# A change to a kernel

A Trainium2 kernel in Tile. Each change is traced through the code before it is run; then its result is given, and at the end why.

## The inputs

From the reference program:

~~~python
D_MODEL = 1024
BATCH = 1
SEQ = 512
DEPTH = 2
GRID_W = 64
CTX_LEN = 256
D_CONV = 512
CONV_K = 31
D_SSD = 512
SSD_HEADDIM = 64
SSD_HEADS = D_SSD // SSD_HEADDIM
SSD_GROUPS = 2
SSD_STATE = 128
SSD_CONV_K = 5
SSD_CHUNK = 128
D_BC = SSD_GROUPS * SSD_STATE
D_XBC = D_SSD + 2 * D_BC
D_MIX = D_CONV + D_SSD
D_IN = 2 * D_CONV + D_SSD + D_XBC + 2 * SSD_HEADS
MOE_GROUPS = 4
MOE_PER_GROUP = 4
N_EXPERTS = MOE_GROUPS * MOE_PER_GROUP
MOE_TOPK = 2
EXPERT_FF = 256
RMS_EPS = 1e-6
LN_EPS = 1e-5
kernel_name = "hymba_conformer_ssd_hmoe_prefix_dit"
_drawn_inputs = setup_inputs
def setup_inputs(seed: int = 0) -> dict:
    key = jax.random.key(seed)
    ks = iter(jax.random.split(key, 40))
    f32 = jnp.float32
    def nrm(shape, scale):
        return scale * jax.random.normal(next(ks), shape, f32)
    def gain(shape):
        return 1.0 + nrm(shape, 0.02)
    dt0 = jnp.exp(jax.random.uniform(next(ks), (DEPTH, 2, SSD_HEADS), f32,
                                     math.log(1e-3), math.log(1e-1)))
    return {
        "x": nrm((BATCH, SEQ, D_MODEL), 1.0),
        "c": nrm((BATCH, D_MODEL), 1.0),
        "ctx": nrm((BATCH, CTX_LEN, D_MODEL), 1.0),
        "c_ctx": nrm((D_MODEL,), 1.0),
        "w_ada": nrm((DEPTH, D_MODEL, 6 * D_MODEL), 0.5 * D_MODEL ** -0.5),
        "b_ada": nrm((DEPTH, 6 * D_MODEL), 0.02),
        "g_mix": gain((DEPTH, D_MODEL)),
        "g_ffn": gain((DEPTH, D_MODEL)),
        "w_in": nrm((DEPTH, D_MODEL, D_IN), D_MODEL ** -0.5),
        "conv_w": nrm((DEPTH, CONV_K, D_CONV), CONV_K ** -0.5),
        "conv_b": nrm((DEPTH, D_CONV), 0.02),
        "conv_ln_g": gain((DEPTH, D_CONV)),
        "conv_ln_b": nrm((DEPTH, D_CONV), 0.02),
        "ssd_conv_w": nrm((DEPTH, SSD_CONV_K, D_XBC), SSD_CONV_K ** -0.5),
        "ssd_conv_b": nrm((DEPTH, D_XBC), 0.02),
        "dt_bias": dt0 + jnp.log(-jnp.expm1(-dt0)),
        "a_log": jnp.log(jax.random.uniform(next(ks), (DEPTH, 2, SSD_HEADS), f32, 1.0, 16.0)),
        "d_skip": gain((DEPTH, SSD_HEADS)),
        "ssd_norm_g": gain((DEPTH, D_SSD)),
        "w_out": nrm((DEPTH, D_MIX, D_MODEL), D_MIX ** -0.5),
        "w_router_group": nrm((DEPTH, D_MODEL, MOE_GROUPS), D_MODEL ** -0.5),
        "b_router_group": nrm((DEPTH, MOE_GROUPS), 0.01),
        "w_router_expert": nrm((DEPTH, D_MODEL, N_EXPERTS), D_MODEL ** -0.5),
        "b_router_expert": nrm((DEPTH, N_EXPERTS), 0.01),
        "w_gate": nrm((DEPTH, N_EXPERTS, D_MODEL, EXPERT_FF), D_MODEL ** -0.5),
        "w_up": nrm((DEPTH, N_EXPERTS, D_MODEL, EXPERT_FF), D_MODEL ** -0.5),
        "w_down": nrm((DEPTH, N_EXPERTS, EXPERT_FF, D_MODEL), EXPERT_FF ** -0.5),
        "g_final": gain((D_MODEL,)),
    }
def setup_inputs(seed=0):
    import zlib
    import numpy as np
    out = dict(_drawn_inputs(seed))
    spreads = {}
    factors = {'ctx': 3.786,
     'c_ctx': 3.158,
     'g_mix': 3.989,
     'g_ffn': 3.431,
     'conv_b': 4.487,
     'conv_ln_g': 7.657,
     'conv_ln_b': 6.524,
     'ssd_conv_b': 4.738,
     'd_skip': 64.0,
     'ssd_norm_g': 6.37,
     'b_router_group': 8.0,
     'b_router_expert': 8.0,
     'g_final': 9.855}
    for name, (base, spread) in spreads.items():
        noise = np.random.default_rng([zlib.crc32(name.encode()), seed]).standard_normal(out[name].shape)
        drawn = base * np.exp(spread * noise) if base else spread * noise
        out[name] = jnp.asarray(drawn.astype(out[name].dtype))
    for name, factor in factors.items():
        out[name] = (out[name] * factor).astype(out[name].dtype)
    return out
~~~

## The kernel

This version passes the check below. Parts that the changes do not touch are left out, as marked.

~~~python
from contextlib import ExitStack
import concourse.bass as bass
import concourse.tile as tile
from concourse import mybir
from concourse.bass import ds
from concourse._compat import with_exitstack
F32 = mybir.dt.float32
F32R = mybir.dt.float32r
BF = mybir.dt.bfloat16
I32 = mybir.dt.int32
AF = mybir.ActivationFunctionType
OP = mybir.AluOpType
AX = mybir.AxisListType
PSUM = bass.MemoryType.PSUM
DRAM = bass.MemoryType.DRAM
P = 128
D = 1024
NL, NX = 512, 256
NT = NL + NX
K8 = 8
NE = 16
NH = 8
RMS_EPS = 1e-6
LN_EPS = 1e-5
EXTRA = (5, 1)
MAXOV = (11, 7)
def bcast(src, offset, ap):
    return bass.AP(tensor=src.tensor, offset=src.offset + offset, ap=ap)
@with_exitstack
def hybrid_kernel(ctx: ExitStack, tc: tile.TileContext, x, c, ctxt, c_ctx, w_ada, b_ada, g_mix, g_ffn,
# ... lines 31 to 35 left out
    V, G, S, T = nc.vector, nc.gpsimd, nc.scalar, nc.tensor
    const = ctx.enter_context(tc.tile_pool(name="const", bufs=1))
    main = ctx.enter_context(tc.tile_pool(name="main", bufs=1))
    sml = ctx.enter_context(tc.tile_pool(name="sml", bufs=2))
    psum = ctx.enter_context(tc.tile_pool(name="psum", bufs=2, space=PSUM))
    dram = ctx.enter_context(tc.tile_pool(name="dram", bufs=1, space=DRAM))
    def mm_tile():
        return psum.tile([P, 1024], F32, name="mm")
    def tp_tile():
        return psum.tile([P, 512], F32, name="tp")
    def sm_tile():
        return psum.tile([P, 512], F32, name="sm")
    def load_x():
        t = main.tile([P, 6, D], F32, name="bigA")
        nc.sync.dma_start(out=t[:, 0:4, :], in_=x[0].rearrange("(c p) d -> p c d", p=P))
        nc.sync.dma_start(out=t[:, 4:6, :], in_=ctxt[0].rearrange("(c p) d -> p c d", p=P))
        return t
    start_stack = ExitStack()
    startp = start_stack.enter_context(tc.tile_pool(name="startp", bufs=1))
    crow = startp.tile([16, P], F32, name="crow")
    nc.sync.dma_start(out=crow[0:8, :], in_=c[0].rearrange("(k p) -> k p", p=P))
    nc.sync.dma_start(out=crow[8:16, :], in_=c_ctx.rearrange("(k p) -> k p", p=P))
    X = load_x()
    prow = startp.tile([120, P], F32, name="prow")
# ... lines 60 to 62 left out
    cwrow = startp.tile([124, 2, P], F32, name="cwrow")
    G.dma_start(out=cwrow, in_=conv_w.rearrange("l t (k p) -> (t k) l p", p=P))
    dtb = const.tile([P, 2, 16], F32, name="dtb")
    G.dma_start(out=dtb.rearrange("p l e -> p (l e)"), in_=bcast(dt_bias, 0, [[0, P], [1, 32]]))
    alog = const.tile([P, 2, 16], F32, name="alog")
    G.dma_start(out=alog.rearrange("p l e -> p (l e)"), in_=bcast(a_log, 0, [[0, P], [1, 32]]))
    dsk = const.tile([P, 2, 8], F32, name="dsk")
    G.dma_start(out=dsk.rearrange("p l e -> p (l e)"), in_=bcast(d_skip, 0, [[0, P], [1, 16]]))
    rb = const.tile([P, 2, 20], F32, name="rb")
    G.dma_start(out=rb[:, :, 0:4], in_=bcast(b_rg, 0, [[0, P], [4, 2], [1, 4]]))
    G.dma_start(out=rb[:, :, 4:20], in_=bcast(b_re, 0, [[0, P], [16, 2], [1, 16]]))
    wr = const.tile([P, 2, K8, 32], F32, name="wr")
# ... lines 75 to 79 left out
    ones = const.tile([P, P], F32, name="ones")
    V.memset(ones, 1.0)
    inv512 = const.tile([P, P], F32, name="inv512")
    V.memset(inv512, 1.0 / 512.0)
    def tri(name, pat, cm, op, dt=F32):
        t = const.tile([P, P], dt, name=name)
        G.affine_select(out=t, in_=ones, pattern=[[pat, P]], compare_op=op, fill=0.0, base=0,
                        channel_multiplier=cm)
        return t
    ident = tri("ident", 1, -1, OP.is_equal)
    LE = tri("LE", 1, -1, OP.is_ge)
    GE = tri("GE", -1, 1, OP.is_ge)
    GT = tri("GT", -1, 1, OP.is_gt)
    LT = tri("LT", 1, -1, OP.is_gt)
    LTb = const.tile([P, P], BF, name="LTb")
    V.tensor_copy(LTb, LT)
    onesb = const.tile([P, P], BF, name="onesb")
    V.memset(onesb, 1.0)
    sel8 = const.tile([P, 4, 2], F32, name="sel8")
    G.affine_select(out=sel8, in_=ones[:, 0:8].rearrange("p (j s) -> p j s", s=2),
                    pattern=[[-32, 4], [-1, 2]], compare_op=OP.is_equal, fill=0.0, base=0,
                    channel_multiplier=1)
    selsum = const.tile([P, 20], F32, name="selsum")
    tmp4 = startp.tile([P, 4, 20], F32, name="tmp4")
    G.affine_select(out=tmp4, in_=ones[:, 0:80].rearrange("p (j s) -> p j s", s=20),
                    pattern=[[-32, 4], [-1, 20]], compare_op=OP.is_equal, fill=0.0, base=0,
                    channel_multiplier=1)
    V.tensor_reduce(selsum, tmp4.rearrange("p j s -> p s j"), axis=AX.X, op=OP.add)
    iota128 = const.tile([P, P], F32, name="iota128")
    G.iota(iota128, pattern=[[1, P]], base=0, channel_multiplier=0, allow_small_or_imprecise_dtypes=True)
    tokid = const.tile([P, 6], F32, name="tokid")
    G.iota(tokid, pattern=[[P, 6]], base=0, channel_multiplier=1, allow_small_or_imprecise_dtypes=True)
    base16 = const.tile([P, 16], F32, name="base16")
    G.iota(base16, pattern=[[P, 16]], base=0, channel_multiplier=0, allow_small_or_imprecise_dtypes=True)
    zrow = const.tile([P, 8], F32, name="zrow")
    V.memset(zrow, 0.0)
    mhalf = const.tile([P, 8], F32, name="mhalf")
    V.memset(mhalf, -0.5)
    def columns(rows, n, name, pool=const):
        ps = sm_tile()
        T.transpose(ps[:, :n], rows, ident[:n, :n])
        t = pool.tile([P, n], F32, name=name)
        V.tensor_copy(t, ps[:, :n])
        return t
# ... lines 124 to 126 left out
    csil = startp.tile([P, 16], F32, name="csil")
    S.activation(csil, ccol, AF.Silu)
    cstat = const.tile([P, K8, 16, 2], F32, name="cstat")
    V.tensor_copy(cstat, csil.rearrange("p (s k) -> p k s", s=2)[:, :, None, :].to_broadcast([P, K8, 16, 2]))
    start_stack.close()
    adad = {}
    adaT = {}
    def ada_steps(l, t):
        bt = main.tile([P, 512], F32, name="ad", bufs=3)
        nc.sync.dma_start(out=bt, in_=bcast(b_ada, l * 6144 + t * 2048, [[512, 4], [0, 32], [1, 512]]))
        gm = None
        if t != 1:
            gm = main.tile([P, 512], F32, name="ad", bufs=3)
# ... lines 140 to 144 left out
        ps = sm_tile()
        for k in range(K8):
            w = main.tile([P, 2048], F32, name="wraw", bufs=3)
            nc.sync.dma_start(out=w, in_=w_ada[l, k * P:(k + 1) * P, t * 2048:(t + 1) * 2048])
            for j in range(4):
                T.matmul(ps[32 * j:32 * j + 32, :], cstat[:, k].rearrange("p r s -> p (r s)"),
                         w[:, j * 512:(j + 1) * 512], start=(k == 0), stop=(k == K8 - 1))
            if k < K8 - 1:
                yield
        sb = bt
        V.tensor_add(sb, ps, bt)
        if gm is not None:
            V.tensor_mul(sb, sb, gm)
        if t == 0:
# ... lines 159 to 162 left out
            at = const.tile([P, 4, 4, 2], F32, name=f"adaT{l}")
            V.tensor_copy(at.rearrange("p c j s -> p (c j s)"), ps[:, 0:32])
            adaT[l] = at
        else:
            ad = dram.tile([P, 512], F32, name=f"ada{l}{t}")
            nc.scalar.dma_start(out=ad, in_=sb)
            adad[l, t] = ad
        yield
    queue = []
    def ada_fill(n):
        while n and queue:
            if next(queue[0], "end") == "end":
                queue.pop(0)
            else:
                n -= 1
    def shift1(l, k, s):
        return adaT[l][:, k % 4, k // 4, s:s + 1]
    def gain1(l, k, s):
        return adaT[l][:, k % 4, 2 + k // 4, s:s + 1]
    def row_bcast(l, *which):
        r = main.tile([P, 2, 2, 512], F32, name="wraw", bufs=3)
        for i, (t, jj, s) in enumerate(which):
            nc.sync.dma_start(out=r[:, i], in_=bcast(adad[l, t], (64 * jj + s) * 512,
                                                     [[0, P], [32 * 512, 2], [1, 512]]))
        return [r[:, i].rearrange("p h f -> p (h f)") for i in range(len(which))]
    def rstd_of(ss, n, width, eps):
        ms = sml.tile([P, 8], F32, name="ms")
        V.tensor_scalar(ms[:, :n], ss[:, :n], 1.0 / width, eps, op0=OP.mult, op1=OP.add)
        r = sml.tile([P, 8], F32, name="rstd")
        G.tensor_tensor(r[:, :n], ms[:, :n], mhalf[:, :n], op=OP.pow)
        return r
    streams = ((0, 4, 0, NL, 0), (4, 6, NL, NT, 1))
    def sumsq(src, ss, i):
        junk = main.tile([P, D], F32, name="t4", bufs=8)
        S.activation(junk, src, AF.Square, accum_out=ss[:, i:i + 1])
    def quarters():
        return [main.tile([P, 4, NT], F32R, name="Hq", bufs=4) for _ in range(4)]
    def modulate(src, n, hi, lo, scale, bias, mode):
        t = main.tile([P, 512], F32, name="t4", bufs=8)
        if mode == 0:
            V.tensor_scalar(t[:, :n], src, scale, bias, op0=OP.mult, op1=OP.add)
        else:
            S.activation(t[:, :n], src, AF.Identity, scale=scale, bias=bias)
        S.copy(hi, t[:, :n])
        (G if mode == 2 else V).tensor_sub(lo, t[:, :n], hi)
    def norm_in(l, X):
        ss = sml.tile([P, 8], F32, name="ss")
# ... lines 210 to 216 left out
        if l == 0:
            st = ExitStack()
            raw = st.enter_context(tc.tile_pool(name="rawp", bufs=1)).tile([P, K8, NT], F32, name="raw")
            for c0, c1, t0, t1, s in streams:
                for k in range(K8):
                    ps = tp_tile()
                    for i in range(c0, c1):
                        T.transpose(ps[:, (i - c0) * P:(i - c0 + 1) * P], X[:, i, k * P:(k + 1) * P], ident)
# ... lines 225 to 227 left out
        q = quarters()
        hh, hl = q[0:2], q[2:4]
        for c0, c1, t0, t1, s in streams if l else ((0, 0, 0, NT, 0),):
            for k in range(K8):
                for d0, d1, s in ((t0, t1, s),) if l else ((0, NL, 0), (NL, NT, 1)):
                    n = d1 - d0
                    if raw is None:
                        src = tp_tile()[:, :n]
                        for i in range(c0, c1):
                            T.transpose(src[:, (i - c0) * P:(i - c0 + 1) * P], X[:, i, k * P:(k + 1) * P], ident)
                        mode = k % 2
                    else:
                        src = raw[:, k, d0:d1]
                        mode = 2 if s else 0
                    modulate(src, n, hh[k // 4][:, k % 4, d0:d1], hl[k // 4][:, k % 4, d0:d1],
                             gain1(l, k, s), shift1(l, k, s), mode)
        if raw is not None:
            st.close()
        return (lambda k, a, b: hh[k // 4][:, k % 4, a:b]), (lambda k, a, b: hl[k // 4][:, k % 4, a:b])
    def load_w(src, c0, n, extra=None):
        kper = 8 if n == P else 4
        w = n + (0 if extra is None else 16)
        ts = []
        for k0 in range(0, K8, kper):
            t = main.tile([P, kper, w], F32, name="wp", bufs=2)
            r = src[k0 * P:(k0 + kper) * P]
            nc.sync.dma_start(out=t[:, :, :n], in_=r[:, c0:c0 + n].rearrange("(k p) n -> p k n", p=P))
            if extra is not None:
                nc.sync.dma_start(out=t[:, :, n:w],
                                  in_=r[:, extra:extra + 16].rearrange("(k p) n -> p k n", p=P))
            ts.append(t)
        return ts
    def split_w(raw, eng):
        parts = []
        kper = K8 // len(raw)
        for t in raw:
            hi = main.tile([P, kper, t.shape[2]], F32R, name="t4", bufs=8)
            lo = main.tile([P, kper, t.shape[2]], F32R, name="t4", bufs=8)
            S.copy(hi, t)
            eng.tensor_sub(lo, t, hi)
            parts.append((hi, lo))
        return [(lambda k, a, b, q=q: parts[k // kper][q][:, k % kper, a:b]) for q in range(2)]
    def weights(reqs, eng):
        raw = [load_w(*reqs[0])]
        nxt = None
        for i in range(len(reqs)):
            cur = nxt if nxt is not None else split_w(raw.pop(0), eng)
            nxt = None
            if i + 1 < len(reqs):
                raw.append(load_w(*reqs[i + 1]))
                nxt = split_w(raw.pop(0), eng)
            yield cur
    def mm3(dst, k, lh, ll, rh, rl):
        T.matmul(dst, lh, rh, start=(k == 0), stop=False)
        T.matmul(dst, lh, rl, start=False, stop=False)
        T.matmul(dst, ll, rh, start=False, stop=(k == K8 - 1))
    for l in range(2):
        last = l == 1
        hh, hl = norm_in(l, X)
        if l == 0:
            queue.extend(ada_steps(*lt) for lt in ((0, 1), (0, 2), (1, 0), (1, 1), (1, 2)))
        if stop == "norm":
            return
        mix_stack = ExitStack()
        mixp = mix_stack.enter_context(tc.tile_pool(name=f"mix{l}", bufs=1))
        xz = main.tile([P, 2, 6, 512], F32, name="bigA")
        xs, zs = xz[:, 0], xz[:, 1]
        BT = mixp.tile([P, 2, NT], F32, name="BT")
        CT = mixp.tile([P, 2, NT], F32, name="CT")
        vt = [mixp.tile([P, NT], F32, name=f"v{i}") for i in range(4)]
        def proj_T(wh, wl, full):
            ps = mm_tile()
            for k in range(K8):
                for t0, t1 in ((0, NL), (NL, NT))[:2 if full else 1]:
                    mm3(ps[:, t0:t1], k, wh(k, 0, P), wl(k, 0, P),
                        hh(k, t0, t1), hl(k, t0, t1))
            return ps
        ng = NL if last else NT
        wi = w_in[l]
        reqs = []
        for i in range(4):
            reqs += [(wi, 512 + P * i, P), (wi, P * i, P)]
        reqs += [(wi, 1024, 256, 2560), (wi, 1280, 256)]
        reqs += [(wi, 1536 + P * ct, P) for ct in range(8)]
        stream = weights(reqs, G)
        for i in range(4):
            wh, wl = next(stream)
            ps = proj_T(wh, wl, not last)
            S.activation(vt[i][:, :ng], ps[:, :ng], AF.Sigmoid)
            ada_fill(1)
            wh, wl = next(stream)
            ps = proj_T(wh, wl, not last)
            V.tensor_mul(vt[i][:, :ng], ps[:, :ng], vt[i][:, :ng])
            ada_fill(2)
        dtr = mixp.tile([P, 2, 6, 8], F32, name="dtr")
        for half in range(2):
            n = 272 if half == 0 else 256
            wh, wl = next(stream)
            for i in range(6):
                if last and i >= 4 and half == 1:
                    continue
                only_dt = last and i >= 4
                a = 256 if only_dt else 0
                ps = tp_tile()
                for k in range(K8):
                    mm3(ps[:, a:n], k, hh(k, i * P, (i + 1) * P), hl(k, i * P, (i + 1) * P),
                        wh(k, a, n), wl(k, a, n))
                if not only_dt:
                    S.activation(zs[:, i, half * 256:half * 256 + 256], ps[:, 0:256], AF.Silu)
                if half == 0:
                    V.tensor_add(dtr[:, :, i, :], ps[:, 256:272].rearrange("p (d h) -> p d h", d=2),
                                 dtb[:, l].rearrange("p (d h) -> p d h", d=2))
            ada_fill(3)
        nch = 6
        dts = mixp.tile([P, 2, 6, 8], F32, name="dts")
        dA = mixp.tile([P, 2, 6, 8], F32, name="dA")
        f96 = lambda t: t.rearrange("p d c h -> p (d c h)")
        u = sml.tile([P, 96], F32, name="sp_u")
        den = sml.tile([P, 96], F32, name="sp_d")
        V.tensor_scalar(den, f96(dtr), -1.0, None, op0=OP.mult)
        V.tensor_tensor(den, den, f96(dtr), op=OP.min)
        S.activation(u, den, AF.Exp)
        V.tensor_scalar(den, u, 2.0, None, op0=OP.add)
        V.reciprocal(den, den)
        V.tensor_mul(u, u, den)
        s2 = sml.tile([P, 96], F32, name="sp_s")
        V.tensor_mul(s2, u, u)
        hn = sml.tile([P, 96], F32, name="sp_h")
        V.tensor_scalar(hn, s2, 2.0 / 17.0, 2.0 / 15.0, op0=OP.mult, op1=OP.add)
        for d in (13, 11, 9, 7, 5, 3, 1):
            V.tensor_mul(hn, hn, s2)
            V.tensor_scalar(hn, hn, 2.0 / d, None, op0=OP.add)
        V.tensor_mul(hn, hn, u)
        V.scalar_tensor_tensor(f96(dts), f96(dtr), 0.0, hn, op0=OP.max, op1=OP.add)
        av = sml.tile([P, 16], F32, name="av")
        S.activation(av, alog[:, l], AF.Exp)
        V.tensor_scalar(av, av, -1.0, None, op0=OP.mult)
        V.tensor_mul(dA, dts, av.rearrange("p (d h) -> p d h", d=2)[:, :, None, :].to_broadcast([P, 2, 6, 8]))
        ps = sm_tile()
        dAf, dAb = dA[:, 0].rearrange("p c h -> p (c h)"), dA[:, 1].rearrange("p c h -> p (c h)")
        for a, b, m, r in ((0, 48, LE, dAf), (48, 96, GE, dAb), (96, 144, GT, dAf), (144, 192, LT, dAb),
                           (192, 288, ones, f96(dA))):
            T.matmul(ps[:, a:b], m, r, start=True, stop=True)
        ex = mixp.tile([P, 3, 2, 6, 8], F32, name="ex")
        S.activation(ex.rearrange("p q d c h -> p (q d c h)"), ps[:, :288], AF.Exp)
        V.tensor_mul(ex[:, 1], ex[:, 1], dts)
        def t2_tile():
            return mixp.tile([P, 512], F32, name="t2", bufs=5)
        def hbc(t, d, c, n):
            return t[:, d, c, :, None].to_broadcast([P, NH, n])
        def hview(t):
            return t.rearrange("p (h q) -> p h q", h=NH)
        for ct in range(8):
            wh, wl = next(stream)
            full = not (last and ct >= 6)
            ps = proj_T(wh, wl, full)
            xpt = main.tile([P, 776], F32, name="t4", bufs=8)
            for a, b in ((0, 2), (514, 518), (774, 776)):
                G.memset(xpt[:, a:b], 0.0)
            S.copy(xpt[:, 2:514], ps[:, 0:512])
            n = 512
            if full:
                S.copy(xpt[:, 518:774], ps[:, 512:768])
                n = 772
            xa = main.tile([P, 772], F32, name="t4", bufs=8)
            for tap in range(5):
                col = pcol[:, 40 + (l * 5 + tap) * 8 + ct:41 + (l * 5 + tap) * 8 + ct]
                if tap == 0:
                    V.tensor_scalar(xa[:, :n], xpt[:, 0:n], col, None, op0=OP.mult)
                else:
                    V.scalar_tensor_tensor(xa[:, :n], xpt[:, tap:tap + n], col, xa[:, :n],
                                           op0=OP.mult, op1=OP.add)
            bcol = pcol[:, 24 + l * 8 + ct:25 + l * 8 + ct]
            segs = ((0, 512, 0), (512, 768, 516))[:2 if full else 1]
            for t0, t1, a0 in segs:
                if ct < 4:
                    dst = xa[:, a0:a0 + t1 - t0]
                elif ct < 6:
                    dst = BT[:, ct - 4, t0:t1]
                else:
                    dst = CT[:, ct - 6, t0:t1]
                S.activation(dst, xa[:, a0:a0 + t1 - t0], AF.Silu, bias=bcol)
                if ct < 4:
                    pt = tp_tile()
                    nch = (t1 - t0) // P
                    for q in range(nch):
                        T.transpose(pt[:, q * P:(q + 1) * P], dst[:, q * P:(q + 1) * P], ident)
                    c0 = t0 // P
                    S.copy(xs[:, c0:c0 + nch, ct * P:(ct + 1) * P],
                           pt[:, :nch * P].rearrange("p (c f) -> p c f", f=P))
            ada_fill(1 + ct % 2)
        def tapc(k, ct):
            return cwcol[l][:, k * 4 + ct:k * 4 + ct + 1]
        acc = mixp.tile([P, 4, NT], F32, name="acc")
        def conv_lat(ct, eng):
            src, dst = vt[ct], acc[:, ct]
            eng.tensor_scalar(dst[:, :NL], src[:, :NL], tapc(15, ct), None, op0=OP.mult)
            s3 = src[:, :NL].rearrange("p (r w) -> p r w", w=64)
            d3 = dst[:, :NL].rearrange("p (r w) -> p r w", w=64)
            for k in range(31):
                o = k - 15
                if o == 0:
                    continue
                a0, a1 = max(0, -o), 64 - max(0, o)
                if ct < 2:
                    da, sa = d3[:, :, a0:a1], s3[:, :, a0 + o:a1 + o]
                else:
                    if abs(o) >= 8:
                        continue
                    b0, b1 = max(0, -o), 8 - max(0, o)
                    da, sa = dst[:, b0 * 64:b1 * 64], src[:, (b0 + o) * 64:(b1 + o) * 64]
                eng.scalar_tensor_tensor(da, sa, tapc(k, ct), da, op0=OP.mult, op1=OP.add)
        def conv_ctx(ct, eng):
            src, dst = vt[ct], acc[:, ct]
            eng.tensor_scalar(dst[:, NL:NT], src[:, NL:NT], tapc(15, ct), None, op0=OP.mult)
            for k in range(31):
                o = k - 15
                if o == 0:
                    continue
                a0, a1 = NL + max(0, -o), NT - max(0, o)
                eng.scalar_tensor_tensor(dst[:, a0:a1], src[:, a0 + o:a1 + o], tapc(k, ct), dst[:, a0:a1],
                                         op0=OP.mult, op1=OP.add)
        for ct in range(4):
            conv_lat(ct, V)
            if not last:
                conv_ctx(ct, V)
        nt_chunks = ng // P
        for ct in range(4):
            V.tensor_scalar(acc[:, ct, :ng], acc[:, ct, :ng], pcol[:, 4 * l + ct:4 * l + ct + 1], None, op0=OP.add)
        sq = mixp.tile([P, NT], F32, name="v0")
        G.tensor_add(sq[:, :ng], acc[:, 0, :ng], acc[:, 1, :ng])
        G.tensor_add(sq[:, :ng], sq[:, :ng], acc[:, 2, :ng])
        G.tensor_add(sq[:, :ng], sq[:, :ng], acc[:, 3, :ng])
        pm = mm_tile()
        for t0, t1 in ((0, NL), (NL, NT))[:1 if last else 2]:
            T.matmul(pm[:, t0:t1], inv512, sq[:, t0:t1], start=True, stop=True)
        V.tensor_tensor(acc[:, :, :ng], acc[:, :, :ng], pm[:, None, :ng].to_broadcast([P, 4, ng]), op=OP.subtract)
        sq2 = [mixp.tile([P, NT], F32, name=f"v{i}") for i in range(4)]
        for ct in range(4):
            S.activation(sq2[ct][:, :ng], acc[:, ct, :ng], AF.Square)
        for ct in (1, 2, 3):
            G.tensor_add(sq2[0][:, :ng], sq2[0][:, :ng], sq2[ct][:, :ng])
        ps = sm_tile()
        for i in range(nt_chunks):
            T.matmul(ps[:, i:i + 1], sq2[0][:, i * P:(i + 1) * P], ones[:, 0:1], start=True, stop=True)
        r = rstd_of(ps, nt_chunks, 512.0, LN_EPS)
        pr = mm_tile()
        for i in range(nt_chunks):
            T.matmul(pr[:, i * P:(i + 1) * P], r[:, i:i + 1].to_broadcast([P, P]), ident, start=True, stop=True)
        V.tensor_mul(acc[:, :, :ng], acc[:, :, :ng], pr[:, None, :ng].to_broadcast([P, 4, ng]))
        for ct in range(4):
            S.activation(acc[:, ct, :ng], acc[:, ct, :ng], AF.Silu, scale=pcol[:, 8 + 4 * l + ct:9 + 4 * l + ct],
                         bias=pcol[:, 16 + 4 * l + ct:17 + 4 * l + ct])
        sng = main.tile([P, 512], F32, name="ad", bufs=3)
        nc.sync.dma_start(out=sng, in_=bcast(ssd_norm_g, l * 512, [[0, P], [1, 512]]))
        Sq = [main.tile([P, 3, 2, 512], F32, name="Hq", bufs=4) for _ in range(2)]
        St = {4: Sq[0][:, 0], 5: Sq[0][:, 1], 0: Sq[0][:, 2], 3: Sq[1][:, 0], 2: Sq[1][:, 1], 1: Sq[1][:, 2]}
        v4 = lambda t: t.rearrange("p d (h q) -> p d h q", h=NH)
        both = lambda t, c, n: t[:, :, c, :, None].to_broadcast([P, 2, NH, n])
        for c in (4, 5, 0, 3, 1, 2):
            xw = main.tile([P, 2, 512], F32, name="t4", bufs=8)
            G.tensor_mul(v4(xw), hview(xs[:, c, :])[:, None].to_broadcast([P, 2, NH, 64]), both(ex[:, 1], c, 64))
            pt = tp_tile()
            for g in range(2):
                T.transpose(pt[:, g * P:(g + 1) * P], BT[:, g, c * P:(c + 1) * P], ident)
            Bt = t2_tile()
            V.tensor_copy(Bt[:, :256], pt[:, :256])
            ps = mm_tile()
            for d in range(2):
                if (d, c) in ((0, 3), (1, 0)):
                    continue
                for g in range(2):
                    T.matmul(ps[:, d * 512 + g * 256:d * 512 + (g + 1) * 256], Bt[:, g * P:(g + 1) * P],
                             xw[:, d, g * 256:(g + 1) * 256], start=True, stop=True)
            d0, d1 = (1, 2) if c == 3 else (0, 1) if c == 0 else (0, 2)
            S.copy(St[c][:, d0:d1].rearrange("p d f -> p (d f)"), ps[:, d0 * 512:d1 * 512])
        chain = ((4, 5, 0, 1, 2), (5, 4, 3, 2, 1))
        for i in range(1, 5):
            for d in range(2):
                c0, c1 = chain[d][i - 1], chain[d][i]
                t = t2_tile()
                V.tensor_mul(hview(t), hview(St[c0][:, d]), hbc(ex[:, 2], d, c1, 64))
                V.tensor_add(St[c1][:, d], St[c1][:, d], t)
        prev = ({5: 4, 0: 5, 1: 0, 2: 1, 3: 2}, {4: 5, 3: 4, 2: 3, 1: 2, 0: 1})
        def prep(c):
            Vf = main.tile([P, NH, P], F32, name="t4", bufs=8)
            Vb = main.tile([P, NH, P], F32, name="t4", bufs=8)
            G.affine_select(out=Vf, in_=hbc(dA, 0, c, P), pattern=[[0, NH], [1, P]],
                            compare_op=OP.is_ge, fill=0.0, base=0, channel_multiplier=-1)
            G.affine_select(out=Vb, in_=hbc(dA, 1, c, P), pattern=[[0, NH], [-1, P]],
                            compare_op=OP.is_ge, fill=0.0, base=0, channel_multiplier=1)
            ps = mm_tile()
            for h in range(2):
                d = ps[:, h * 512:(h + 1) * 512].rearrange("p (h q) -> p h q", q=P)
                T.matmul(d, GT, Vf[:, 4 * h:4 * h + 4, :], start=True, stop=False)
                T.matmul(d, LT, Vb[:, 4 * h:4 * h + 4, :], start=False, stop=True)
            E = main.tile([P, NH, P], F32, name="t4", bufs=8)
            S.activation(E.rearrange("p h q -> p (h q)"), ps, AF.Exp)
            Kf = main.tile([P, NH, P], F32, name="t4", bufs=8)
            Kb = main.tile([P, NH, P], F32, name="t4", bufs=8)
            G.affine_select(out=Kf, in_=hbc(dts, 0, c, P), pattern=[[0, NH], [1, P]],
                            compare_op=OP.is_ge, fill=0.0, base=0, channel_multiplier=-1)
            G.affine_select(out=Kb, in_=hbc(dts, 1, c, P), pattern=[[0, NH], [-1, P]],
                            compare_op=OP.is_ge, fill=0.0, base=0, channel_multiplier=1)
            V.tensor_add(Kf, Kf, Kb)
            V.tensor_mul(E, E, Kf)
            return E
        def fin(c, E):
            Y = t2_tile()
            G.tensor_mul(hview(Y), hview(xs[:, c, :]), dsk[:, l, :, None].to_broadcast([P, NH, 64]))
            dirs = [d for d in range(2) if c in prev[d]]
            pf = mm_tile()
            for d in dirs:
                H = St[prev[d][c]][:, d]
                for g in range(2):
                    T.matmul(pf[:, d * 512 + g * 256:d * 512 + (g + 1) * 256], CT[:, g, c * P:(c + 1) * P],
                             H[:, g * 256:(g + 1) * 256], start=True, stop=True)
            for i, d in enumerate(dirs):
                t = t2_tile()
                V.tensor_mul(hview(t), hview(pf[:, d * 512:(d + 1) * 512]), hbc(ex[:, 0], d, c, 64))
                (V if i else G).tensor_add(Y, Y, t)
            pq = sm_tile()
            for g in range(2):
                T.matmul(pq[:, g * P:(g + 1) * P], BT[:, g, c * P:(c + 1) * P], CT[:, g, c * P:(c + 1) * P],
                         start=True, stop=True)
            V.tensor_mul(E.rearrange("p (g h) q -> p g h q", g=2), E.rearrange("p (g h) q -> p g h q", g=2),
                         pq[:, :256].rearrange("p (g q) -> p g q", g=2)[:, :, None, :].to_broadcast([P, 2, 4, P]))
            py = sm_tile()
            for h in range(NH):
                T.matmul(py[:, h * 64:(h + 1) * 64], E[:, h, :], xs[:, c, h * 64:(h + 1) * 64],
                         start=True, stop=True)
            V.tensor_add(Y, Y, py)
            V.tensor_mul(Y, Y, zs[:, c, :])
            junk = t2_tile()
            ss = sml.tile([P, 8], F32, name="ss")
            S.activation(junk, Y, AF.Square, accum_out=ss[:, 0:1])
            r = rstd_of(ss, 1, 512.0, RMS_EPS)
            V.scalar_tensor_tensor(Y, Y, r[:, 0:1], sng, op0=OP.mult, op1=OP.mult)
            pt = tp_tile()
            for f in range(4):
                T.transpose(pt[:, f * P:(f + 1) * P], Y[:, f * P:(f + 1) * P], ident)
            p3 = pt.rearrange("p (f t) -> p f t", f=4)
            S.copy(mss[0][:, :, c * P:(c + 1) * P], p3)
            V.tensor_sub(mss[1][:, :, c * P:(c + 1) * P], p3, mss[0][:, :, c * P:(c + 1) * P])
        mss = [main.tile([P, 4, NT], F32R, name="Hq", bufs=4) for _ in range(2)]
        order = (1, 2, 0, 3) if last else (4, 5, 1, 2, 0, 3)
        ada_fill(99)
        E = prep(order[0])
        for i, c in enumerate(order):
            En = prep(order[i + 1]) if i + 1 < len(order) else None
            fin(c, E)
            E = En
        mcv = [main.tile([P, 4, NT], F32R, name="Hq", bufs=4) for _ in range(2)]
        for ct in range(4):
            S.copy(mcv[0][:, ct, :ng], acc[:, ct, :ng])
            (V if ct % 2 else G).tensor_sub(mcv[1][:, ct, :ng], acc[:, ct, :ng], mcv[0][:, ct, :ng])
        mh = lambda k, a, b: (mcv, mss)[k // 4][0][:, k % 4, a:b]
        ml = lambda k, a, b: (mcv, mss)[k // 4][1][:, k % 4, a:b]
        mix_stack.close()
        if stop == f"mix{l}":
            return
        moe_stack = ExitStack()
        moep = moe_stack.enter_context(tc.tile_pool(name=f"moe{l}", bufs=1))
        nchk = 4 if last else 6
        ntok = nchk * P
        E_x, M_x = EXTRA[l], MAXOV[l]
        nblk = NE + M_x
        nst = (NE + E_x) * P
        h2d = dram.tile([ntok, D], F32, name=f"h2d{l}")
        ysl = dram.tile([nst + 1, D], F32, name=f"ysl{l}")
        nc.sync.dma_start(out=ysl[nst:nst + 1, :].rearrange("o (p k) -> (o p) k", p=P), in_=zrow)
        X1 = main.tile([P, 6, D], F32, name="bigA")
        if not last:
            nc.sync.dma_start(out=X1[:, 0:4, :], in_=x[0].rearrange("(c p) d -> p c d", p=P))
            nc.sync.dma_start(out=X1[:, 4:6, :], in_=ctxt[0].rearrange("(c p) d -> p c d", p=P))
        else:
            nc.sync.dma_start(out=X1[:, 0:4, :], in_=xsave)
        act_streams = streams[:1 if last else 2]
        rows = row_bcast(l, *[(1, 0, st[4]) for st in act_streams])
        stream = weights([(w_out[l], 256 * n4, 256) for n4 in range(4)], G)
        for n4 in range(4):
            wh, wl = next(stream)
            cs = slice(256 * n4, 256 * n4 + 256)
            for c0, c1, t0, t1, s in act_streams:
                for i0 in range(c0, c1, 2):
                    ps = sm_tile()
                    for i in range(i0, i0 + 2):
                        d = ps[:, (i - i0) * 256:(i - i0 + 1) * 256]
                        for k in range(K8):
                            mm3(d, k, mh(k, i * P, (i + 1) * P), ml(k, i * P, (i + 1) * P), wh(k, 0, 256), wl(k, 0, 256))
                    t = main.tile([P, 2, 256], F32, name="ad", bufs=3)
                    V.tensor_mul(t, ps.rearrange("p (c f) -> p c f", c=2),
                                 rows[s][:, None, cs].to_broadcast([P, 2, 256]))
                    V.tensor_add(X1[:, i0:i0 + 2, cs], X1[:, i0:i0 + 2, cs], t)
        dbg(f"x1_{l}", X1[:, :ng // P], F32)
        if stop == f"wout{l}":
            return
        h2q = [main.tile([P, 4, NT], F32, name="Hq", bufs=4) for _ in range(2)]
        for c0, c1, t0, t1, s in act_streams:
            gr, sr = row_bcast(l, (2, 0, s), (1, 1, s))
            for i in range(c0, c1):
                ss = sml.tile([P, 8], F32, name="ss")
                sumsq(X1[:, i, :], ss, 0)
                r = rstd_of(ss, 1, D, RMS_EPS)
                h2 = main.tile([P, D], F32, name="t4", bufs=8)
# ... lines 633 to 635 left out
                for h in range(2):
                    pt = tp_tile()
                    for k in range(4):
                        T.transpose(pt[:, k * P:(k + 1) * P], h2[:, (4 * h + k) * P:(4 * h + k + 1) * P], ident)
                    S.copy(h2q[h][:, :, i * P:(i + 1) * P], pt.rearrange("p (k t) -> p k t", k=4))
        pl = mm_tile()
        for kk in range(2):
            for t0, t1 in ((0, NL), (NL, NT))[:1 if last else 2]:
                for j in range(4):
                    T.matmul(pl[32 * j:32 * j + 32, t0:t1], wr[:, l, kk * 4 + j, :], h2q[kk][:, j, t0:t1],
                             start=(kk == 0), stop=(kk == 1))
        lp = main.tile([P, NT], F32, name="t4", bufs=8)
# ... lines 648 to 651 left out
        def rt(name, *shape, dt=F32):
            return moep.tile([P, *shape], dt, name=name)
        C = nchk
# ... lines 655 to 657 left out
        def bc4(t, n=4):
            return t[:, :, None].to_broadcast([P, C, n])
        def first_onehot(vals, mx, name):
            eq = rt(name + "e", C, 4)
            V.tensor_tensor(eq, vals, bc4(mx), op=OP.is_equal)
            for j in range(1, 4):
                V.tensor_max(eq[:, :, j], eq[:, :, j], eq[:, :, j - 1])
            oh = rt(name, C, 4)
            V.tensor_copy(oh[:, :, 0], eq[:, :, 0])
            V.tensor_sub(oh[:, :, 1:4], eq[:, :, 1:4], eq[:, :, 0:3])
            return oh
        gmax = rt("gmax", C)
        V.tensor_reduce(gmax, L4, axis=AX.X, op=OP.max)
# ... lines 671 to 674 left out
        V.tensor_reduce(gprob, ge, axis=AX.X, op=OP.add)
# ... lines 676 to 682 left out
        V.tensor_reduce(emax, el, axis=AX.X, op=OP.max)
# ... lines 684 to 686 left out
        V.tensor_reduce(v1, el, axis=AX.X, op=OP.max)
# ... lines 688 to 691 left out
        V.tensor_reduce(v2, el2, axis=AX.X, op=OP.max)
# ... lines 693 to 700 left out
        OH = rt("OH", 2, C, 16)
        for q, o in enumerate((oh1, oh2)):
            V.tensor_mul(OH[:, q].rearrange("p c (g e) -> p c g e", g=4), ohg[:, :, :, None].to_broadcast([P, C, 4, 4]),
                         o[:, :, None, :].to_broadcast([P, C, 4, 4]))
# ... lines 705 to 715 left out
        R = rt("R", C, 16)
        V.tensor_add(R, pk[:, :C * 16].rearrange("p (c e) -> p c e", e=16), cum[:, :C])
        nov = rt("nov", 16)
        V.tensor_scalar(nov, cnt, 128.0, None, op0=OP.is_gt)
# ... lines 720 to 732 left out
        SL = rt("SL", C, 16)
# ... lines 734 to 737 left out
        slot = rt("slot", 2, C)
        V.tensor_reduce(slot, OH, axis=AX.X, op=OP.add)
# ... lines 740 to 742 left out
        V.tensor_scalar(slotc, slot, float(nst), None, op0=OP.min)
        bi, ri = rt("bi", 2, C, dt=I32), rt("ri", 2, C, dt=I32)
        V.tensor_scalar(bi, sloti, 7, None, op0=OP.arith_shift_right)
        V.tensor_scalar(ri, sloti, 127, None, op0=OP.bitwise_and)
# ... lines 747 to 749 left out
        RK = [main.tile([P, C, P], F32, name="t4", bufs=8) for q in range(2)]
# ... lines 751 to 753 left out
        BO = rt("BO", 2 * C, nblk, 2)
# ... lines 755 to 770 left out
        eb = moep.tile([1, M_x + 1], F32, name="eb")
        ebc = moep.tile([1, M_x, 16], F32, name="ebc")
# ... lines 773 to 777 left out
        ebi = moep.tile([1, M_x + 1], I32, name="ebi")
        V.tensor_copy(ebi, eb)
        idxd = dram.tile([M_x, P], I32, name=f"idxd{l}")
        cwd = dram.tile([M_x, P], F32, name=f"cwd{l}")
        ebd = dram.tile([M_x, 1], I32, name=f"ebd{l}")
# ... lines 783 to 794 left out
        def load_expert(e, kind):
            if kind == 0:
                ts = [moep.tile([P, 6144], F32, name="we", bufs=1)]
            elif kind == 1:
                ts = [main.tile([P, 3072], F32, name="Hq", bufs=4) for _ in range(2)]
            else:
                ts = [main.tile([P, 2048], F32, name="wraw", bufs=3) for _ in range(3)]
# ... lines 802 to 804 left out
            W = []
            for j, (sr, nk) in enumerate(zip(srcs, (8, 8, 2))):
                f = 2048 // nk
                parts = []
# ... lines 809 to 821 left out
        def gather(icol):
            xg = main.tile([P, D], F32, name="t4", bufs=8)
            G.indirect_dma_start(out=xg, out_offset=None, in_=h2d,
                                 in_offset=bass.IndirectOffsetOnAxis(ap=icol, axis=0))
            return xg
        def turn(xg):
            xT = main.tile([P, K8, P], F32, name="t4", bufs=8)
            xg3 = xg.rearrange("t (p k) -> t k p", k=K8)
            for h in range(2):
                pt = tp_tile()
                for k in range(4):
                    T.transpose(pt[:, k * P:(k + 1) * P], xg3[:, 4 * h + k, :], ident)
                (S.copy if h else V.tensor_copy)(xT[:, 4 * h:4 * h + 4, :], pt.rearrange("p (k t) -> p k t", k=4))
            return xT
        def up(w, xT, wcol):
            ph = sm_tile()
            for q in range(2):
                for k in range(K8):
                    T.matmul(ph[:, q * 256:(q + 1) * 256], xT[:, k, :], w[q][k], start=(k == 0), stop=(k == K8 - 1))
            hid = main.tile([P, 512], F32, name="ad", bufs=3)
            S.activation(hid[:, 0:256], ph[:, 0:256], AF.Silu)
            V.scalar_tensor_tensor(hid[:, 0:256], hid[:, 0:256], wcol, ph[:, 256:512], op0=OP.mult, op1=OP.mult)
            return hid
        def turn_hid(hid):
            pt = sm_tile()
            h3 = hid[:, 0:256].rearrange("t (p k) -> t k p", k=2)
            for k in range(2):
                T.transpose(pt[:, k * P:(k + 1) * P], h3[:, k, :], ident)
            V.tensor_copy(hid[:, 256:512], pt[:, 0:256])
            return hid[:, 256:512].rearrange("p (k t) -> p k t", k=2)
        def down(w, hT, dst):
            py = mm_tile()
            for h in range(2):
                for k in range(2):
                    T.matmul(py[:, h * 512:(h + 1) * 512], hT[:, k, :], w[2][k][:, h * 512:(h + 1) * 512],
                             start=(k == 0), stop=(k == 1))
            y = main.tile([P, D], F32, name="t4", bufs=8)
            V.tensor_copy(y[:, 0:512], py[:, 0:512])
            S.copy(y[:, 512:1024], py[:, 512:1024])
            if dst is not None:
                nc.scalar.dma_start(out=dst, in_=y)
            return y
        nb = NE + E_x
        ws, hids = {}, {}
        def fetch(b):
            if b < NE:
                e = b
            else:
                e = nc.sync.value_load(ebi[0:1, b - NE:b - NE + 1], min_val=0, max_val=NE - 1)
            ws[b] = load_expert(e, (0, 1, 1, 2)[b % 4])
            return gather(idx[:, b:b + 1])
        xT = turn(fetch(0))
        for b in range(nb):
            xg = fetch(b + 1) if b + 1 < nb else None
            hids[b] = up(ws[b], xT, cw[:, b:b + 1])
            hT = turn_hid(hids[b - 1]) if b else None
            if xg is not None:
                xT = turn(xg)
            if b:
# ... lines 881 to 884 left out
        with tc.For_i(E_x, nrun) as i:
            ic = moep.tile([P, 1], I32, name="icl")
            nc.sync.dma_start(out=ic, in_=idxd[ds(i, 1)].rearrange("a p -> p a"))
            wc = moep.tile([P, 1], F32, name="wcl")
            nc.sync.dma_start(out=wc, in_=cwd[ds(i, 1)].rearrange("a p -> p a"))
            ec = moep.tile([1, 1], I32, name="ecl")
# ... lines 891 to 894 left out
            icf = moep.tile([P, 1], F32, name="icf")
            V.tensor_copy(icf, ic)
            for c0, c1, t0, t1, s in act_streams:
                for j in range(c0, c1):
                    pick = moep.tile([P, P], F32, name="pick")
# ... lines 900 to 903 left out
                    t = main.tile([P, D], F32, name="t4", bufs=8)
                    V.tensor_mul(t, py, grow[s])
                    V.tensor_add(X1[:, j, :], X1[:, j, :], t)
        for c0, c1, t0, t1, s in act_streams:
            for i in range(c0, c1):
                ya = main.tile([P, D], F32, name="t4", bufs=8)
                yb = main.tile([P, D], F32, name="t4", bufs=8)
                for q, t in enumerate((ya, yb)):
                    G.indirect_dma_start(out=t, out_offset=None, in_=ysl,
                                         in_offset=bass.IndirectOffsetOnAxis(ap=slotc[:, q, i:i + 1], axis=0))
# ... lines 914 to 920 left out
        X = X1
        if not last:
            xsave = dram.tile([NL, D], F32, name="xsave")
            xsave = xsave.rearrange("(c p) d -> p c d", p=P)
            nc.scalar.dma_start(out=xsave, in_=X[:, 0:4, :])
    gf = main.tile([P, D], F32, name="t4", bufs=8)
    nc.sync.dma_start(out=gf, in_=bcast(g_final, 0, [[0, P], [1, D]]))
    ss = sml.tile([P, 8], F32, name="ss")
# ... lines 929 to 931 left out
    for i in range(4):
        o = main.tile([P, D], F32, name="t4", bufs=8)
        V.scalar_tensor_tensor(o, X[:, i, :], r[:, i:i + 1], gf, op0=OP.mult, op1=OP.mult)
        nc.sync.dma_start(out=out[0, i * P:(i + 1) * P, :], in_=o)
_INS = ["x", "c", "ctx", "c_ctx", "w_ada", "b_ada", "g_mix", "g_ffn", "w_in", "conv_w", "conv_b",
# ... lines 937 to 939 left out
_OUTS = [((1, 512, 1024), "float32")]
def kernel(**inputs):
# ... lines 942 to 948 left out
    for name in _INS:
        a = _np.ascontiguousarray(inputs[name])
        arrays[f"in_{name}_dram"] = a
        args.append(nc.dram_tensor(f"in_{name}_dram", a.shape, _mybir.dt.from_np(a.dtype), kind="ExternalInput").ap())
    for i, (shape, dtype) in enumerate(_OUTS):
        dt = _mybir.dt.from_np(_np.dtype(dtype))
        args.append(nc.dram_tensor(f"out_{i}_dram", shape, dt, kind="ExternalOutput").ap())
# ... lines 956 to 961 left out
~~~

## The check

Each version is built for the chip and then run in the instruction-level simulator with its race detector on. The run must end, and the outputs must be finite and agree with the reference within bounds. A version can fail by a data race, a semaphore race, a deadlock, NaN or inf, wrong values, a read of memory that it has not written, or a refusal by the build. The simulator fills memory that was never written with NaN and refuses most reads of bytes that still belong to an earlier tile. Tile gives a tile its slot at its first write; tiles of one tag take their slots in the order in which the code first writes them, while other ready work may be reordered; a deadlock over slots is found when the kernel is built.

## Change 1, to the kernel above

~~~diff
--- before.py
+++ after.py
@@ -307,8 +307,10 @@
         reqs = []
         for i in range(4):
             reqs += [(wi, 512 + P * i, P), (wi, P * i, P)]
-        reqs += [(wi, 1024, 256, 2560), (wi, 1280, 256)]
-        reqs += [(wi, 1536 + P * ct, P) for ct in range(8)]
+        reqs += [(wi, 1024, 256, 2560)]
+        cts = (4, 5, 0, 1, 2, 3, 6, 7)
+        reqs += [(wi, 1536 + P * ct, P) for ct in cts]
+        reqs += [(wi, 1280, 256)]
         stream = weights(reqs, G)
         for i in range(4):
             wh, wl = next(stream)
@@ -320,24 +322,25 @@
             V.tensor_mul(vt[i][:, :ng], ps[:, :ng], vt[i][:, :ng])
             ada_fill(2)
         dtr = mixp.tile([P, 2, 6, 8], F32, name="dtr")
-        for half in range(2):
+        def z_chunk(half, i, wh, wl):
             n = 272 if half == 0 else 256
-            wh, wl = next(stream)
-            for i in range(6):
-                if last and i >= 4 and half == 1:
-                    continue
-                only_dt = last and i >= 4
-                a = 256 if only_dt else 0
-                ps = tp_tile()
-                for k in range(K8):
-                    mm3(ps[:, a:n], k, hh(k, i * P, (i + 1) * P), hl(k, i * P, (i + 1) * P),
-                        wh(k, a, n), wl(k, a, n))
-                if not only_dt:
-                    S.activation(zs[:, i, half * 256:half * 256 + 256], ps[:, 0:256], AF.Silu)
-                if half == 0:
-                    V.tensor_add(dtr[:, :, i, :], ps[:, 256:272].rearrange("p (d h) -> p d h", d=2),
-                                 dtb[:, l].rearrange("p (d h) -> p d h", d=2))
-            ada_fill(3)
+            only_dt = last and i >= 4
+            if only_dt and half == 1:
+                return
+            a = 256 if only_dt else 0
+            ps = tp_tile()
+            for k in range(K8):
+                mm3(ps[:, a:n], k, hh(k, i * P, (i + 1) * P), hl(k, i * P, (i + 1) * P),
+                    wh(k, a, n), wl(k, a, n))
+            if not only_dt:
+                S.activation(zs[:, i, half * 256:half * 256 + 256], ps[:, 0:256], AF.Silu)
+            if half == 0:
+                V.tensor_add(dtr[:, :, i, :], ps[:, 256:272].rearrange("p (d h) -> p d h", d=2),
+                             dtb[:, l].rearrange("p (d h) -> p d h", d=2))
+        wh, wl = next(stream)
+        for i in range(6):
+            z_chunk(0, i, wh, wl)
+        ada_fill(3)
         nch = 6
         dts = mixp.tile([P, 2, 6, 8], F32, name="dts")
         dA = mixp.tile([P, 2, 6, 8], F32, name="dA")
@@ -377,7 +380,7 @@
             return t[:, d, c, :, None].to_broadcast([P, NH, n])
         def hview(t):
             return t.rearrange("p (h q) -> p h q", h=NH)
-        for ct in range(8):
+        def xbc_tile(ct):
             wh, wl = next(stream)
             full = not (last and ct >= 6)
             ps = proj_T(wh, wl, full)
@@ -415,7 +418,22 @@
                     c0 = t0 // P
                     S.copy(xs[:, c0:c0 + nch, ct * P:(ct + 1) * P],
                            pt[:, :nch * P].rearrange("p (c f) -> p c f", f=P))
+        for ct in cts[:6]:
+            xbc_tile(ct)
             ada_fill(1 + ct % 2)
+        def rest():
+            for ct in cts[6:]:
+                xbc_tile(ct)
+                yield
+            wh, wl = next(stream)
+            for i in range(6):
+                z_chunk(1, i, wh, wl)
+                if i % 2:
+                    yield
+        left = rest()
+        def fill(n):
+            for _ in range(n):
+                next(left, None)
         def tapc(k, ct):
             return cwcol[l][:, k * 4 + ct:k * 4 + ct + 1]
         acc = mixp.tile([P, 4, NT], F32, name="acc")
@@ -501,6 +519,8 @@
                              xw[:, d, g * 256:(g + 1) * 256], start=True, stop=True)
             d0, d1 = (1, 2) if c == 3 else (0, 1) if c == 0 else (0, 2)
             S.copy(St[c][:, d0:d1].rearrange("p d f -> p (d f)"), ps[:, d0 * 512:d1 * 512])
+            if c != 4:
+                fill(1)
         chain = ((4, 5, 0, 1, 2), (5, 4, 3, 2, 1))
         for i in range(1, 5):
             for d in range(2):
@@ -571,12 +591,14 @@
             V.tensor_sub(mss[1][:, :, c * P:(c + 1) * P], p3, mss[0][:, :, c * P:(c + 1) * P])
         mss = [main.tile([P, 4, NT], F32R, name="Hq", bufs=4) for _ in range(2)]
         order = (1, 2, 0, 3) if last else (4, 5, 1, 2, 0, 3)
-        ada_fill(99)
+        fill(99)
         E = prep(order[0])
         for i, c in enumerate(order):
             En = prep(order[i + 1]) if i + 1 < len(order) else None
             fin(c, E)
+            ada_fill(5)
             E = En
+        ada_fill(99)
         mcv = [main.tile([P, 4, NT], F32R, name="Hq", bufs=4) for _ in range(2)]
         for ct in range(4):
             S.copy(mcv[0][:, ct, :ng], acc[:, ct, :ng])
~~~

### Trace

1. The diff, hunk by hunk.
- Hunk 1: reorders `reqs` to z half 0, then xBC tiles in the order `cts = (4, 5, 0, 1, 2, 3, 6, 7)`, then z half 1. Touches tags "wp" (2 slots) and "t4" (8 slots) through `weights`.
- Hunk 2: turns the z loop into `z_chunk`; only half 0 runs here. Touches "tp", `zs`, `dtr`, and reads `hh`, `hl` (tag "Hq"). One `ada_fill(3)` goes.
- Hunk 3: turns the `ct` loop body into `xbc_tile(ct)`. Touches "mm", "tp", "t4", `BT`, `CT`, `xs`; reads `hh`, `hl` through `proj_T`.
- Hunk 4: runs six tiles at once and defers ct 6, 7 and z half 1 into the generator `rest`, advanced by `fill`.
- Hunk 5: calls `fill(1)` inside the state loop after each chunk except `c == 4`. That loop writes `St`, tag "Hq".
- Hunk 6: replaces `ada_fill(99)` by `fill(99)`, adds `ada_fill(5)` after each `fin` and `ada_fill(99)` after the loop. Touches "ad", "wraw", "sm".

2. Do requests and consumers still match? `reqs` holds 8 conv requests, then `(wi, 1024, 256, 2560)`, then columns 1536 + 128·ct for ct = 4, 5, 0, 1, 2, 3, 6, 7, then `(wi, 1280, 256)`: 18 entries. Consumers: 8 conv, half 0, `cts[:6]`, `cts[6:]`, half 1. The order agrees, and the `return` in `z_chunk` equals the old `continue`.

3. Where does the deferred work land? The state loop runs c = 4, 5, 0, 3, 1, 2. `fill(1)` after c=5 traces `xbc_tile(6)`, after c=0 `xbc_tile(7)`, after c=3 z chunks 0 and 1, after c=1 chunks 2 and 3, after c=2 chunks 4 and 5 (empty when `last`). `fill(99)` finds the generator spent. `CT` and `zs[:, c, :]` are first read in `fin`, traced after all of this, so no read precedes its writer. The state loop itself reads `xs`, `BT` and `ex`, all written by `cts[:6]` and half 0.

4. Who holds the four "Hq" slots? `quarters()` makes four tiles `[P, 4, NT]` with `name="Hq", bufs=4`, 12288 bytes per partition each, and `hh, hl = q[0:2], q[2:4]`. All four are written by `modulate` in `norm_in`, so slots 0 to 3 are all taken. Each is released only after its last reader. `proj_T` and `z_chunk` run k = 0..7 over `hh(k, ...)` and `hl(k, ...)`; `k // 4` selects both tiles of each pair, so every projection reads all four tiles.

5. When does the next "Hq" tile want a slot? `Sq = [main.tile([P, 3, 2, 512], F32, name="Hq", bufs=4) for _ in range(2)]`. `Sq[0]` is first written on the first trip, c=4, by `S.copy(St[c][:, d0:d1]..., ps[:, d0 * 512:d1 * 512])`. `Sq[1]` is first written at c=3. Before the change the last reader of `hh`/`hl` was `proj_T` of ct 7, traced well before this copy. After the change the last readers are the z half 1 matmuls, traced after c=2 in layer 0. So the copy at c=4 must wait for a release that depends on `xbc_tile(6)`, `xbc_tile(7)` and six z chunks, all traced later.

6. Can the later work run ahead of the blocked copy? Ready work may be reordered, so the wait alone is no cycle; the slots it needs decide. Tag "mm" has `bufs=2`, `[P, 1024]` fp32 = 2 banks each. First writes in code order:
- m1: `ps` of c=4, written by the state matmuls. Its only reader is the `S.copy` into `St[4]` = `Sq[0][:, 0]`.
- m2: `ps` of c=5. Its only reader is the `S.copy` into `St[5]` = `Sq[0][:, 1]`.
- m3: `ps = mm_tile()` in `proj_T` of `xbc_tile(6)`, traced by the `fill(1)` after c=5.
Tiles of one tag are first written in code order, so m3 comes after m1 and m2 and needs one of them released.

7. The cycle, followed round. m3 waits for the release of m1 or m2. Both releases wait for their `S.copy` into `Sq[0]`. `Sq[0]` waits for an "Hq" slot. Every "Hq" slot is held by a tile that the `mm3` calls writing m3 read (step 4). Those matmuls cannot start without m3's slot. The skip `if c != 4` is what puts two state tiles ahead of m3, filling both slots. No other reader or release breaks the ring, and it is fixed by code order, on any schedule. It arises already at l = 0, and a deadlock over slots is found when the kernel is built.

8. Would skipping that first link leave a way out? No. Even with m3 placed, `xbc_tile(7)`'s tile follows the c=0 state tile, read only by a copy into `Sq[0][:, 2]`. The z half 1 chunks take "tp" tiles after the `pt` tiles of c=0 and c=3, whose matmul consumers write further "mm" tiles and hold `xw` in "t4". The release of `hh`/`hl` sits behind several more state tiles that need `Sq`.

9. "t4" pressure before that point. `weights` splits one request ahead: at the yield of ct 3 the hi/lo pair for ct 6 is already traced, and it stays live across the conv section until the first `fill`. That is 2 of 8 slots; the conv section allocates from `mixp`, not "t4". At `xbc_tile(7)` the look-ahead splits z half 1 into 4 tiles; with ct 7's pair and `xpt` that is at most 7 of 8, since the pair's last readers, the matmuls of `proj_T`, come before `xa` is first written. Tight, but it lies after the cycle of step 7.

10. The moved `ada_fill` calls. Each of the five queued generators gives 8 yields, 40 in all. Before the conv section the calls give 4·3 + 3 + (1+2+1+2+1+2) = 24, which ends (0,1), (0,2), (1,0) without popping the last. The remaining 16 steps move among the `fin` calls. `sng` then holds one "ad" slot until the last `fin`; (1,1) takes `bt` only, (1,2) takes `bt` and `gm`, so the peak is 3 of 3 once (1,1)'s `bt` is stored. An open `ps = sm_tile()` accumulation spans the `fin` calls, leaving one "sm" slot for `pq` then `py`; `pq` is read by the `V.tensor_mul` into `E` before `py` is written, so one slot serves. Lines 140 to 144 and 159 to 162 of `ada_steps` are left out and not judged.

11. New operands: none changes engine, memory or dtype; space is unchanged, as no tag grows. `adad[0, 1]` and `adad[0, 2]` are written within the first 16 steps, before `row_bcast` reads them.

12. Weighing. The indices, shapes and write-before-read order hold, so wrong values or unwritten reads are not expected. The ring "Hq" → `Sq[0]` copy → "mm" m1/m2 → `proj_T` of ct 6 → release of `hh`/`hl` is certain on every schedule and is met at build in layer 0, before any simulation. The tight "t4" count is only a possible second deadlock of the same class. The forecast is a slot deadlock found by the build.

Verdict before the run: it deadlocks (chance of passing: 3 in 100).

### Result

The version deadlocked.

~~~text
DeadlockException: Deadlock detected!
Tile bigA_2860 (needed by I-2861, InstDMACopy from kernel.py::623) is waiting for a slot of tag 'bigA' (without tag= or offset=, a tile's tag is its name) of pool 'main' (bufs=1); all of that tag's slots are held by bigA_401.
Tile wraw_2473 (needed by I-2474, InstDMACopy from kernel.py::148) is waiting for a slot of tag 'wraw' (without tag= or offset=, a tile's tag is its name) of pool 'main' (bufs=3); all of that tag's slots are held by wraw_2455, wraw_2461, wraw_2467.
Tile ad_2563 (needed by I-2565, InstDMACopy from kernel.py::143) is waiting for a slot of tag 'ad' (without tag= or offset=, a tile's tag is its name) of pool 'main' (bufs=3); all of that tag's slots are held by ad_1976, ad_2452, ad_2561.
Tile wp_2866 (needed by I-2867, InstDMACopy from kernel.py::254) is waiting for a slot of tag 'wp' (without tag= or offset=, a tile's tag is its name) of pool 'main' (bufs=2); all of that tag's slots are held by wp_2086, wp_2088.
Tile Hq_1978 (needed by I-1992, InstTensorCopy from kernel.py::521) is waiting for a slot of tag 'Hq' (without tag= or offset=, a tile's tag is its name) of pool 'main' (bufs=4); all of that tag's slots are held by Hq_329, Hq_330, Hq_331, Hq_332.
Tile mm_2012 (needed by I-2013, InstMatmult from kernel.py::281) is waiting for a slot of tag 'mm' (without tag= or offset=, a tile's tag is its name) of pool 'psum' (bufs=2); all of that tag's slots are held by mm_1987, mm_2000.
If the tiles on a line above must be live at the same time, raise bufs= for their tag or give some of them another tag.
  line 978, in kernel: with _tile.TileContext(nc, schedule_with_timeline_sim=True) as tc:
~~~

## Trying a fix

Steps 5 to 7 found it: Hq_1978 (`Sq[0]`) waits on Hq_329 to Hq_332, and mm_2012 (`proj_T`, line 281) on mm_1987 and mm_2000. A repair must trace all `rest` work before `Sq`; the conv section qualifies, taking no "Hq" tile.

~~~diff
--- before.py
+++ after.py
@@ -470,4 +470,5 @@
             if not last:
                 conv_ctx(ct, V)
+            fill(1)
         nt_chunks = ng // P
         for ct in range(4):
@@ -497,4 +498,5 @@
             S.activation(acc[:, ct, :ng], acc[:, ct, :ng], AF.Silu, scale=pcol[:, 8 + 4 * l + ct:9 + 4 * l + ct],
                          bias=pcol[:, 16 + 4 * l + ct:17 + 4 * l + ct])
+        fill(99)
         sng = main.tile([P, 512], F32, name="ad", bufs=3)
         nc.sync.dma_start(out=sng, in_=bcast(ssd_norm_g, l * 512, [[0, P], [1, 512]]))
@@ -520,6 +522,4 @@
             d0, d1 = (1, 2) if c == 3 else (0, 1) if c == 0 else (0, 2)
             S.copy(St[c][:, d0:d1].rearrange("p d f -> p (d f)"), ps[:, d0 * 512:d1 * 512])
-            if c != 4:
-                fill(1)
         chain = ((4, 5, 0, 1, 2), (5, 4, 3, 2, 1))
         for i in range(1, 5):
@@ -592,5 +592,4 @@
         mss = [main.tile([P, 4, NT], F32R, name="Hq", bufs=4) for _ in range(2)]
         order = (1, 2, 0, 3) if last else (4, 5, 1, 2, 0, 3)
-        fill(99)
         E = prep(order[0])
         for i, c in enumerate(order):
~~~

Four `fill(1)` calls spread ct 6, ct 7 and z chunks 0 to 3 over the conv tiles; `fill(99)` ends chunks 4 and 5 before `Sq`, so every reader of `hh`/`hl` is traced before its successor in "Hq". No tag grows. "t4" needs at most 7 of 8 at ct 7, every release lying earlier in the code. The moved `ada_fill` calls, with 3 of 3 "ad" slots, remain the main untested risk, judged small. Chance of passing: 85 in 100.

The patched version passed the check.

The run confirms that this build finds no slot deadlock and the outputs agree; it was not run on a chip, and no edit was tested alone. The patch cures the fault by tracing the deferred work before the state loop instead of within it. "A repair must trace all `rest` work before `Sq`" is too strong: a tag with free slots for `St` would also break the ring. The forecast's `ada_fill` doubt is closed.

## Why change 1 failed

A tile gets its slot at its first write, and tiles of one tag are first written in code order, as the check's statement has it. Work that must end before a full tag frees a slot must therefore not wait for a slot of another tag when all of that tag's slots are held by tiles that cannot be freed until the full tag frees one. Before the change the `Sq` lines were safe because every reader of `hh` and `hl` was traced before them. The cycle is in the kernel's own slot order, so no schedule exists.

On a chip. The build stops while the instructions are being ordered, so no program exists and nothing reaches a chip.

The trace in hindsight. Step 7 decided it, on the slot counts of steps 4 to 6. One clause of step 8 is false: the `pt` tiles have no matmul consumers, since their only reader is `V.tensor_copy(Bt[:, :256], pt[:, :256])`, so their "tp" slots do not wait for an "mm" tile; the ring of step 7 does not rest on it. Step 8's "several more state tiles" then holds of code order alone: past the first link, only the c=0 tile, ahead of that of `xbc_tile(7)` in "mm", still blocks work that the release of `hh` and `hl` waits for.

Step 9's "t4" count at `xbc_tile(7)` remains in the patched version, but there it comes before the `xw` tiles, and that build found no deadlock. Step 10's arrangement of `ada_fill(5)` among the `fin` calls is kept, so its worry about "ad" and "sm" slots is closed for this order. Step 10's counts rested partly on left-out lines of `ada_steps`.

To carry over. When work that reads long-lived tiles is deferred past the first write of a new tile of the same full tag, list what frees a slot, then check whether the deferred work needs a slot of another tag, such as a two-slot PSUM tag, whose holders each have a reader that waits for that new tile.
